# A change to a kernel

A Trainium2 kernel in Tile. Each change is traced through the code before it is run; then its result is given, and at the end why.

## The inputs

From the reference program:

~~~python
D_MODEL = 2048
BATCH = 1
SEQ = 256
DEPTH = 1
MIX_WIDTH = D_MODEL
ATTN_WIDTH = MIX_WIDTH // 2
SSM_WIDTH = MIX_WIDTH - ATTN_WIDTH
HEAD_DIM = 64
N_Q_HEADS = ATTN_WIDTH // HEAD_DIM
KV_RATIO = 8
N_KV_HEADS = N_Q_HEADS // KV_RATIO
KV_DIM = N_KV_HEADS * HEAD_DIM
WINDOW = 128
SSM_GROUP = 16
N_SSM_GROUPS = SSM_WIDTH // SSM_GROUP
STATE = 64
IN_COLS = ATTN_WIDTH + 2 * KV_DIM + SSM_WIDTH
D_FF = ((8 * D_MODEL // 3 + 255) // 256) * 256
CONV_WIDTH = 3
EPS = 1e-6
NEG = -1e30
kernel_name = "hybrid_swa_s5_convffn_sandwich_adaln"
_drawn_inputs = setup_inputs
def setup_inputs(seed: int = 0) -> dict:
    key = jax.random.key(seed)
    ks = jax.random.split(key, 32)
    nrm = jax.random.normal
    G, P, H = N_SSM_GROUPS, STATE, SSM_GROUP
    return {
        "x": nrm(ks[0], (BATCH, SEQ, D_MODEL), jnp.float32),
        "c": nrm(ks[1], (BATCH, D_MODEL), jnp.float32),
        "w_ada": nrm(ks[2], (DEPTH, D_MODEL, 6 * D_MODEL), jnp.float32) * (0.5 * D_MODEL ** -0.5),
        "b_ada": nrm(ks[3], (DEPTH, 6 * D_MODEL), jnp.float32) * 0.02,
        "g_pre_mix": 1.0 + 0.1 * nrm(ks[4], (DEPTH, D_MODEL), jnp.float32),
        "g_post_mix": 1.0 + 0.1 * nrm(ks[5], (DEPTH, D_MODEL), jnp.float32),
        "w_in": nrm(ks[6], (DEPTH, D_MODEL, IN_COLS), jnp.float32) * D_MODEL ** -0.5,
        "attn_sinks": nrm(ks[7], (DEPTH, N_Q_HEADS), jnp.float32),
        "lam_re": -0.5 + 0.01 * nrm(ks[8], (DEPTH, G, P), jnp.float32),
        "lam_im": jnp.pi * jnp.arange(P, dtype=jnp.float32)[None, None, :]
                  + 0.01 * nrm(ks[9], (DEPTH, G, P), jnp.float32),
        "log_step": jax.random.uniform(ks[10], (DEPTH, G), jnp.float32,
                                       minval=math.log(1e-3), maxval=math.log(1e-1)),
        "ssm_b_re": nrm(ks[11], (DEPTH, G, P, H), jnp.float32) * (2 * H) ** -0.5,
        "ssm_b_im": nrm(ks[12], (DEPTH, G, P, H), jnp.float32) * (2 * H) ** -0.5,
        "ssm_c_re": nrm(ks[13], (DEPTH, G, H, P), jnp.float32) * 0.5,
        "ssm_c_im": nrm(ks[14], (DEPTH, G, H, P), jnp.float32) * 0.5,
        "ssm_d": nrm(ks[15], (DEPTH, G, H), jnp.float32),
        "w_glu": nrm(ks[16], (DEPTH, SSM_WIDTH, SSM_WIDTH), jnp.float32) * SSM_WIDTH ** -0.5,
        "g_attn_out": 1.0 + 0.1 * nrm(ks[17], (DEPTH, ATTN_WIDTH), jnp.float32),
        "g_ssm_out": 1.0 + 0.1 * nrm(ks[18], (DEPTH, SSM_WIDTH), jnp.float32),
        "w_out": nrm(ks[19], (DEPTH, MIX_WIDTH, D_MODEL), jnp.float32) * MIX_WIDTH ** -0.5,
        "g_pre_ffn": 1.0 + 0.1 * nrm(ks[20], (DEPTH, D_MODEL), jnp.float32),
        "g_post_ffn": 1.0 + 0.1 * nrm(ks[21], (DEPTH, D_MODEL), jnp.float32),
        "w_up": nrm(ks[22], (DEPTH, D_MODEL, 2 * D_FF), jnp.float32) * D_MODEL ** -0.5,
        "conv_w": nrm(ks[23], (DEPTH, CONV_WIDTH, 2 * D_FF), jnp.float32) * CONV_WIDTH ** -0.5,
        "conv_b": nrm(ks[24], (DEPTH, 2 * D_FF), jnp.float32) * 0.01,
        "w_down": nrm(ks[25], (DEPTH, D_FF, D_MODEL), jnp.float32) * D_FF ** -0.5,
    }
def setup_inputs(seed=0):
    import zlib
    import numpy as np
    out = dict(_drawn_inputs(seed))
    spreads = {}
    factors = {'attn_sinks': 3.227, 'lam_re': 8.0, 'conv_b': 7.389}
    for name, (base, spread) in spreads.items():
        noise = np.random.default_rng([zlib.crc32(name.encode()), seed]).standard_normal(out[name].shape)
        drawn = base * np.exp(spread * noise) if base else spread * noise
        out[name] = __import__('jax').numpy.asarray(drawn.astype(out[name].dtype))
    for name, factor in factors.items():
        out[name] = (out[name] * factor).astype(out[name].dtype)
    return out
~~~

## The kernel

This version passes the check below. Parts that the changes do not touch are left out, as marked.

~~~python
import math
from contextlib import ExitStack
import concourse.bass as bass
import concourse.tile as tile
from concourse import mybir
from concourse._compat import with_exitstack
F32 = mybir.dt.float32
F32R = mybir.dt.float32r
AF = mybir.ActivationFunctionType
ALU = mybir.AluOpType
AX = mybir.AxisListType
PSUM = bass.MemoryType.PSUM
DRAM = bass.MemoryType.DRAM
P = 128
D = 2048
KD = D // P
S = 256
FF = 5632
KF = FF // P
HD = 64
T = 8
NC = S // T
NQ = 32
SH = 16
EPS = 1e-6
NEG = -1e30
LATE = 11
DV = (2, 3)
MAGIC = 12582912.0
TWO_PI = 2.0 * math.pi
TP1 = 6.28125
# ... lines 32 to 42 stand in the diff
               ("g_attn", 8), ("g_ssm", 8), ("sinks", 16), ("lam_re", 32), ("lam_im", 32), ("log_step", 32)):
    C1[_n] = (_off, _w)
    _off += _w
C1W = _off
C1A = C1["lam_re"][0]
def dap(ap, offset, dims):
    return bass.AP(tensor=ap.tensor, offset=ap.offset + offset, ap=[list(d) for d in dims])
@with_exitstack
def decoder_layer(ctx: ExitStack, tc: tile.TileContext, i, out):
    nc = tc.nc
    ctx.enter_context(tc.manual_schedule(engines={mybir.EngineType.SP}))
    V, A, G, PE = nc.vector, nc.scalar, nc.gpsimd, nc.tensor
# ... lines 55 to 67 left out
    const = ctx.enter_context(tc.tile_pool(name="const", bufs=1, reuse_waits="tile"))
    rawp = ctx.enter_context(tc.tile_pool(name="rawp", bufs=6, reuse_waits="tile"))
    keep = ctx.enter_context(tc.tile_pool(name="keep", bufs=1, reuse_waits="tile"))
    dram = ctx.enter_context(tc.tile_pool(name="dram", bufs=1, space=DRAM))
    psum = ctx.enter_context(tc.tile_pool(name="psum", bufs=1, space=PSUM))
    def bank(b, name):
        return psum.tile([P, 512], F32, tag=f"b{b}", name=name)
    cnt = [0]
    def raw(src, cols, name, q=None):
        cnt[0] += 1
        t = rawp.tile([P, 2048], F32, tag="raw", name=f"{name}_{cnt[0]}")
        (q or nc.sync).dma_start(t[:, :cols], src)
        return t
    c1 = const.tile([P, C1A], F32, name="c1")
    nc.sync.dma_start(c1, i["consts"][:, :C1A])
    def col(name):
        o_, w_ = C1[name]
        return c1[:, o_:o_ + w_]
    ident = col("ident")
# ... lines 87 to 92 left out
    stat = const.tile([P, 64], F32, name="stat")
    neg_half = const.tile([P, 2], F32, name="neg_half")
    V.memset(neg_half, -0.5)
    ones = const.tile([P, 32], F32, name="ones")
    V.memset(ones, 1.0)
    sel = const.tile([P, 1], F32, name="sel")
    V.reduce_sum(sel, ident[:, ::32], axis=AX.X)
    csil = const.tile([P, KD], F32, name="csil")
    A.activation(csil, col("cT"), AF.Exp, scale=-1.0)
    V.tensor_scalar_add(csil, csil, 1.0)
    V.reciprocal(csil, csil)
    V.tensor_mul(csil, csil, col("cT"))
    s0 = ExitStack()
    s0.enter_context(tc.manual_schedule(engines={mybir.EngineType.Pool}))
# ... lines 107 to 113 stand in the diff
    bp1 = const.tile([P, 6 * KD], F32, name="bp1")
# ... lines 115 to 128 stand in the diff
    def rstd_of(dst, sums, width, n):
        V.tensor_scalar(dst, sums, 1.0 / n, EPS, ALU.mult, ALU.add)
        G.tensor_tensor(dst, dst, neg_half[:, :width], ALU.pow)
    def act_scale(dst, src, s_):
        A.activation(dst, src, AF.Copy, scale=s_)
    act = ctx.enter_context(tc.tile_pool(name="act", bufs=1, reuse_waits="tile"))
    s1 = ExitStack()
    s1p = ExitStack()
    p1 = s1.enter_context(tc.tile_pool(name="p1", bufs=1, reuse_waits="tile"))
    p2b = s1.enter_context(tc.tile_pool(name="p2b", bufs=1, reuse_waits="tile"))
    p2 = s1p.enter_context(tc.tile_pool(name="p2", bufs=1, reuse_waits="tile", side="right"))
    hT = [act.tile([P, 8, S], F32, tag=f"A{j}", name=f"hT{j}") for j in range(2)]
    xsq = p1.tile([P, 2, D], F32, tag="Z0", name="xsq")
    czd = p2.tile([P, 2048], F32, tag="X", name="czd")
    rbc = czd[:, 1664:1664 + S]
    for tt in range(2):
        V.tensor_tensor_reduce(xsq[:, tt], x0[:, tt], x0[:, tt], 1.0, 0.0, ALU.mult, ALU.add, accum_out=stat[:, tt:tt + 1])
    t1 = p1.tile([P, 4096], F32, tag="Z1", name="t1")
# ... lines 147 to 160 left out
    G.tensor_tensor(edt, e_col, log_dt, ALU.pow)
    rstd_of(stat[:, 2:4], stat[:, 0:2], 2, D)
    for tt in range(2):
        for k in range(0, KD, 4):
            ps = bank(4 + (k // 4) % 2, "ps_xt")
            for kk in range(4):
                PE.transpose(ps[:, kk * P:(kk + 1) * P], x0[:, tt, (k + kk) * P:(k + kk + 1) * P], ident)
            A.copy(hT[k // 8][:, k % 8:k % 8 + 4, tt * P:(tt + 1) * P], ps.rearrange("p (a b) -> p a b", a=4))
    def norm_rows(dst, r, ps):
        for tt in range(2):
            diag = xsq[:, 0, tt * P:(tt + 1) * P]
# ... lines 172 to 183 stand in the diff
    ld_win(0)
    ld_ada(1)
    b_in = tmp1(2, NQ, SH)
    nc.sync.dma_start(b_in, i["ssm_b"])
    b_re, b_im = b_in[:, 0], b_in[:, 1]
    mag, ang, nn, rr, ab, sn, cs = (tmp1(NQ) for _ in range(7))
    dt = edt
    V.tensor_mul(mag, lr, dt)
    G.tensor_tensor(mag, e_col, mag, ALU.pow)
# ... lines 193 to 204 left out
    A.activation(cs, ab, AF.Sin, scale=-1.0, bias=half_pi)
# ... lines 206 to 225 left out
    den, t0, am1, fr, fi = (tmp1(NQ) for _ in range(5))
# ... lines 227 to 271 left out
        ps = bank(7, "ps_wt")
# ... lines 273 to 278 left out
    bd = p2b.tile([P, 2, NQ, 2 * SH], F32, tag="V", name="bd")
    G.memset(bd, 0.0)
    dd = p2.tile([P, 2, 3 * P], F32, tag="s", name="dd", bufs=2)[:, 0, :P].rearrange("p (a b) -> p a b", a=T)
    G.dma_start(dd, i["d_diag"])
    mask = p2.tile([P, 2 * P], F32, name="mask")
    G.dma_start(mask, i["mask"])
    c_in = czd[:, 0:1024].rearrange("p (a b c) -> p a b c", a=2, b=NQ)
    ztmp = czd[:, 1152:1664].rearrange("p (a b c) -> p a b c", a=QN, b=T)
    ld_win(1)
    nc.sync.dma_start(c_in, i["ssm_c"])
    Z = []
    def z_chunk(qc, e=G, ztmp=ztmp):
        if qc == 0:
            Z.extend(p1.tile([P, NQ, T, SH], F32, tag=f"Z{r}", name=f"Z{r}") for r in range(2))
        qs = slice(qc * QN, (qc + 1) * QN)
        pr, pi, pn = (pw[r][:, qs, :T] for r in range(3))
# ... lines 295 to 302 stand in the diff
    def ld_winb(k4):
        wb[k4] = raw(i["w_in_b"][k4], 2048, "winb")
    def proj_a(k, cts):
        hk = hT[k // 8][:, k % 8]
# ... lines 307 to 341 stand in the diff
        for k in range(-1, KD):
            n = k + 1
            if n == 2:
                sv = ExitStack()
                sv.enter_context(tc.manual_schedule(engines={mybir.EngineType.DVE}))
            turn = W_AT.index(k) if k in W_AT else None
            if 1 < n < KD:
# ... lines 349 to 363 stand in the diff
                    w_turn(turn, 0)
                proj_a(k, range(8, 11))
                if turn is not None:
                    w_turn(turn, 1)
                proj_a(k, range(11, 14))
            if n == 2:
                sc_re, sc_im, sc_t = a8[0][:, :, 0], a8[1][:, :, 1], a8[1][:, :, 0]
                G.tensor_copy(sc_re[:, :, 0], pw[0][:, :, T])
                G.tensor_copy(sc_im[:, :, 0], pw[1][:, :, T])
                for m in (1, 2, 4):
                    t = sc_t[:, :, :m]
                    sr = sc_re[:, :, m - 1:m].to_broadcast([P, NQ, m])
                    si = sc_im[:, :, m - 1:m].to_broadcast([P, NQ, m])
                    zr, zi = sc_re[:, :, :m], sc_im[:, :, :m]
                    orr, oi = sc_re[:, :, m:2 * m], sc_im[:, :, m:2 * m]
                    G.tensor_mul(orr, zr, sr)
                    G.tensor_mul(t, zi, si)
                    G.tensor_sub(orr, orr, t)
                    G.tensor_mul(oi, zr, si)
                    G.tensor_mul(t, zi, sr)
                    G.tensor_add(oi, oi, t)
                G.tensor_copy(a8[0][:, :, 1], sc_re)
                G.tensor_scalar_mul(a8[1][:, :, 0], sc_im, -1.0)
            if n in W_AT:
                w_chunk(W_AT.index(n), V)
            if n == W_AT[-1] + 1:
                for g2 in range(2):
                    A.copy(bd[g2 * HD:(g2 + 1) * HD, :, :, g2 * SH:(g2 + 1) * SH], bb[g2 * HD:(g2 + 1) * HD])
                kd = p1.tile([P, P, T], F32, tag="bb", name="kd")
                ztmp2 = kd[:, :P // 2].rearrange("p (a b c) d -> p a b (c d)", a=QN, b=T)
            if n in Z_AT:
                z_chunk(Z_AT.index(n), V, ztmp2)
# ... lines 396 to 404 stand in the diff
        row = dram.tile(list(src.shape), F32, name=f"row_{cnt[0]}")
        nc.gpsimd.dma_start(row, src)
        return row
# ... lines 408 to 414 stand in the diff
    def proj_held(acc, held, tt, n):
        tk = slice(tt * P, (tt + 1) * P)
        half, n2 = n // 2, n % 2
        for _, kk, nk, hi, lo, wh, wl, of in held:
            if of == half:
                for a_, b_, last in ((hi, wh, False), (hi, wl, False), (lo, wh, True)):
                    PE.matmul(acc[tt * 4 + n], lhsT=a_[:, tk], rhs=b_[:, n2 * 512:(n2 + 1) * 512],
                              start=False, stop=(kk == nk - 1 and last))
    def proj_tokens(acc, kk, nk, hi, lo, wh, wl, half, tts=(0, 1)):
        for tt in tts:
            tk = slice(tt * P, (tt + 1) * P)
            for a_, b_, first, last in ((hi, wh, True, False), (hi, wl, False, False), (lo, wh, False, True)):
                for n2 in range(2):
                    PE.matmul(acc[tt * 4 + half * 2 + n2], lhsT=a_[:, tk], rhs=b_[:, n2 * 512:(n2 + 1) * 512],
                              start=(kk == 0 and first), stop=(kk == nk - 1 and last))
    s1m = ExitStack()
    s1m.enter_context(tc.manual_schedule(engines={mybir.EngineType.PE}))
# ... lines 432 to 446 stand in the diff
        pairs.append((ps[:, 2 * P:2 * P + 2], part, vec * KD + m))
    def cols():
        res, part, o = pairs.pop(0)
        ada_cols(part, 2, res)
        A.copy(ada[:, o:o + 2], res)
    accB = []
    def mm_winb(k4, kk):
        if k4 + kk == 0:
            accB.extend(bank(b, f"accB{b}") for b in (5, 6))
        wt = wb[k4]
        k = 4 * k4 + kk
        for ct in range(4):
            PE.matmul(accB[ct // 2][:, (ct % 2) * S:(ct % 2 + 1) * S], lhsT=wt[:, kk * 512 + ct * P:kk * 512 + (ct + 1) * P],
                      rhs=hT[k // 8][:, k % 8], start=(k == 0 and ct % 2 == 0), stop=(k == KD - 1), skip_group_check=True)
    uT = act.tile([P, 2, T, 4, NC], F32, tag="B0", name="uT")
    ud = dram.tile([2, T, SH, 8, 4 * NC], F32, name="ud")
    U = act.tile([P, 2, 8, 4, NC], F32, tag="B1", name="U")
    for b in range(4):
        m4 = 2 * b % 4
        (A.copy if b % 2 == 0 else V.tensor_copy)(
            uT[:, b // 2, ::-1, m4:m4 + 2].rearrange("p j m c -> p m j c"), accA[b].rearrange("p (m c j) -> p m j c", m=2, j=T))
# ... lines 468 to 471 left out
    kT = p2.tile([P, S], F32, name="kT")
    vT = p2.tile([P, 3 * P], F32, tag="pT", name="vT", bufs=2)[:, :S]
    A.copy(kT, accA[4][:, :S])
    A.copy(vT, accA[4][:, S:])
    qT = p2.tile([P, 8, S], F32, tag="X", name="qT")
    def q_tiles(b, e):
        e(qT[:, 2 * b:2 * b + 2].rearrange("p a b -> p (a b)"), (accA[5], accA[6], *accB)[b])
    q_tiles(0, V.tensor_copy)
# ... lines 480 to 493 stand in the diff
            for r in range(2):
                for q4 in range(4):
                    q = (half * 4 + q8) * 4 + q4
                    PE.matmul(ps[q4 * 32:(q4 + 1) * 32, q8 * P:(q8 + 1) * P], lhsT=bd[:, r, q],
                              rhs=Z[r][:, q].rearrange("p a b -> p (a b)"), start=(r == 0), stop=(r == 1),
# ... lines 499 to 511 stand in the diff
    def v_bank(vb):
        ps = bank((2, 3, 4, 7)[vb], "ps_v")
        for b4 in range(4):
            for q4 in range(4):
                q, g2 = vb * 8 + (b4 // 2) * 4 + q4, b4 % 2
                PE.matmul(ps[32 * q4:32 * q4 + 32, b4 * P:(b4 + 1) * P], lhsT=u_of(2 * q + g2),
                          rhs=W[:, q, :, g2 * HD:(g2 + 1) * HD], start=True, stop=True, tile_position=(0, 32 * q4),
                          skip_group_check=True)
        V.tensor_copy(vt(vb).rearrange("p (q r) (g s) -> p q r g s", q=2, g=2),
                      ps.rearrange("p (q g r s) -> p q r g s", q=2, g=2, r=2))
    def v_turn(vb):
        if vb == 0:
            Vs.append(p2b.tile([P, NQ, 2, NC], F32, tag="V", name="Vs"))
        ps = bank((2, 3, 4, 7)[vb], "ps_vtr")
# ... lines 526 to 532 left out
    def scan(n):
        XB = Vs[0].rearrange("p q r (b i) -> p q r b i", b=NB)
        for st in range(steps[0], steps[0] + n):
            if st < NI - 1:
                i_ = st + 1
                s1_, s2_ = st1[:, :, :, :NB], st2[:, :, :, :NB]
                V.tensor_mul(s1_, XB[:, :, :, :, i_ - 1], a8[0][:, :, :, :1].to_broadcast([P, NQ, 2, NB]))
                V.tensor_mul(s2_, XB[:, :, ::-1, :, i_ - 1], a8[1][:, :, :, :1].to_broadcast([P, NQ, 2, NB]))
                V.tensor_add(s1_, s1_, XB[:, :, :, :, i_])
                V.tensor_add(XB[:, :, :, :, i_], s1_, s2_)
            else:
                b_ = st - NI + 2
                c_ = XB[:, :, :, b_ - 1, NI - 1:NI]
                V.tensor_mul(st1, a8[0], c_.to_broadcast([P, NQ, 2, NI]))
                V.tensor_mul(st2, a8[1], c_[:, :, ::-1].to_broadcast([P, NQ, 2, NI]))
                V.tensor_add(st1, st1, st2)
                V.tensor_add(XB[:, :, :, b_], XB[:, :, :, b_], st1)
        steps[0] += n
    X2 = []
    CH = NC // 2
    def x2_half(ch):
        if ch == 0:
            X2.extend(act.tile([P, NQ // 2, 2, 2, NC], F32, tag=t, name=f"X2{t}") for t in ("A0", "B0"))
            for half in range(2):
                G.memset(X2[half], 0.0)
        c0 = max(ch * CH, 1)
        for half in range(2):
            for g2 in range(2):
                rows = slice(g2 * HD, (g2 + 1) * HD)
                (V.tensor_copy if ch and g2 else A.copy)(
                    X2[half][rows, :, :, g2, c0:(ch + 1) * CH],
                    Vs[0][rows, half * 16:half * 16 + 16, :, c0 - 1:(ch + 1) * CH - 1])
    M = []
    def toeplitz():
# ... lines 567 to 573 stand in the diff
        pss[hp] = [bank(((0, 1), (5, 6))[hp > 3 and hp % 2][h2], "ps_s") for h2 in range(2)]
        for qs, ks, os_ in ((slice(0, P), slice(0, P), slice(0, P)), (slice(P, S), slice(0, S), slice(P, 3 * P))):
            for h2 in range(2):
                rows = slice(h2 * HD, (h2 + 1) * HD)
                PE.matmul(pss[hp][h2][:, os_], lhsT=qT[rows, hp, qs], rhs=kT[rows, ks], start=True, stop=True,
                          tile_position=(h2 * HD, 0), skip_group_check=True)
    def att_max(hp):
        if hp > 1 and hp % 3 == 2:
            s_ = prob[hp] = p1.tile([P, 2, 3 * P], F32, tag="bb", name="s_")
        else:
            s_ = prob[hp] = p2.tile([P, 2, 3 * P], F32, tag="s", name="s_", bufs=2)
        st = ast[:, hp]
        for h2 in range(2):
            sink = col("sinks")[:, hp + 8 * h2:hp + 8 * h2 + 1]
            for b, bs in ((0, slice(0, P)), (1, slice(P, 3 * P))):
# ... lines 589 to 595 left out
    def att_norm(hp):
        st, s_ = ast[:, hp], prob[hp]
        V.tensor_add(st[:, :, 2:4], st[:, :, 2:4], st[:, :, 4:6])
        V.reciprocal(st[:, :, 2:4], st[:, :, 2:4])
        for h2 in range(2):
            for b, bs in ((0, slice(0, P)), (1, slice(P, 3 * P))):
                V.tensor_scalar_mul(s_[:, h2, bs], s_[:, h2, bs], st[:, h2, 2 + b:3 + b])
    def pv(hp, heads=(0, 1)):
        s_ = prob[hp]
        pT = pts.setdefault(hp, [])
        for h2 in heads:
            psp = bank((4, 3 if hp < 4 else 4 if hp < 6 else 6)[h2], "ps_p")
            for b in range(3):
                PE.transpose(psp[:, b * P:(b + 1) * P], s_[:, h2, b * P:(b + 1) * P], ident)
            pT.append(p2.tile([P, 3 * P], F32, tag="pT", name="pT", bufs=2))
            A.copy(pT[h2], psp[:, :3 * P])
    def att_out(hp):
        pT = pts.pop(hp)
        o = bank(7, "ps_o")
        for tk, kt, pb, first, last in ((slice(0, P), 0, 0, True, True), (slice(P, S), 0, 1, True, False),
                                        (slice(P, S), 1, 2, False, True)):
            for h2 in range(2):
                rows = slice(h2 * HD, (h2 + 1) * HD)
                PE.matmul(o[rows, tk], lhsT=vtok[:, kt, rows], rhs=pT[h2][:, pb * P:(pb + 1) * P], start=first, stop=last,
                          tile_position=(0, h2 * HD), skip_group_check=True)
        A.copy(qT[:, hp], o[:, :S])
    zys = []
    psy = {}
    def y_mu(yb, n4s=range(4)):
        if yb not in psy:
            psy[yb] = bank((2, 3)[yb % 2], "ps_y")
        for n4 in n4s:
            for g4 in range(4):
                g = 4 * (yb * 4 + n4) + g4
                PE.matmul(psy[yb][32 * g4:32 * g4 + 32, n4 * P:(n4 + 1) * P], lhsT=u_of(g), rhs=M[0][:, g % 8, :, g // 8], start=(n4 == 0),
                          stop=False, tile_position=(0, 32 * g4), skip_group_check=True)
    def y_cx(yb, n4s=range(4)):
        if yb == 0 and n4s[0] == 0:
            zys.append(p2b.tile([P, 2, T, 8, SH], F32, tag="V", name="zy"))
        ps = psy[yb]
        for n4 in n4s:
            n = yb * 4 + n4
            cs_ = slice(n4 * P, (n4 + 1) * P)
            for r in range(2):
                for q2 in range(2):
                    q = 2 * n + q2
                    PE.matmul(ps[HD * q2:HD * q2 + HD, cs_], lhsT=X2[q // 16][:, q % 16, r].rearrange("p a b -> p (a b)"),
                              rhs=Z[r][:, q].rearrange("p a b -> p (a b)"), start=False, stop=(r == 1),
                              tile_position=(0, HD * q2), skip_group_check=True)
    def y_block(yb, n4s=range(4)):
        y_mu(yb, n4s)
        y_cx(yb, n4s)
    def y_out(yb):
        ps = psy.pop(yb)
        n8 = (yb % 2) * 4
        V.tensor_copy(zys[0][:, yb // 2, :, n8:n8 + 4].rearrange("p j n h -> p n j h"),
                      ps.rearrange("p (n j h) -> p n j h", n=4, j=T))
    zTs = []
    def z_part(n):
        if n == 0:
            zTs.append(act.tile([P, 2, 4, NC, T], F32, tag="A1", name="zT"))
        zT = zTs[0]
        ps = bank(n % 2, "ps_z")
        for jj in range(4):
# ... lines 660 to 668 stand in the diff
            third.append(p2.tile([P, 2, 3 * P], F32, tag="s", name="s_sq", bufs=2).rearrange("p a b -> p (a b)"))
        sq_sum, scr = third[0][:, :S], third[0][:, S:2 * S]
        if m == 0:
            G.tensor_mul(sq_sum, qT[:, m], qT[:, m])
        else:
            G.tensor_mul(scr, qT[:, m], qT[:, m])
            G.tensor_add(sq_sum, sq_sum, scr)
    mh = [None, None]
    ml = [None, None]
    def sum_rows(ps, sq, m=0, first=None, last=None):
        first = m == 0 if first is None else first
        last = m == 7 if last is None else last
        for tt in range(2):
            PE.matmul(ps[:, tt:tt + 1], lhsT=sq[:, tt * P:(tt + 1) * P], rhs=ones[:, :1], start=(first and tt == 0),
                      stop=last, skip_group_check=True)
    def att_highs(m0, m1):
        if m0 == 0:
            mh[0] = [pz.tile([P, S], F32R, tag=f"mh{m}", name="mh0") for m in range(8)]
        for m in range(m0, m1):
            A.activation(mh[0][m], qT[:, m], AF.Copy, scale=col("g_attn")[:, m:m + 1])
    def att_lows(m0, m1):
        if m0 == 0:
            ml[0] = act.tile([P, 8, S], F32R, tag="A0", name="ml0")
        for m in range(m0, m1):
            V.scalar_tensor_tensor(ml[0][:, m], qT[:, m], col("g_attn")[:, m:m + 1], mh[0][m].bitcast(F32), ALU.mult,
                                   ALU.subtract)
    def B(k4, *kks):
        for kk in kks:
# ... lines 697 to 709 stand in the diff
    pv(0)
    B(0, 2)
# ... lines 712 to 802 stand in the diff
    att_out(4)
    att_norm(6)
# ... lines 805 to 821 stand in the diff
    s2 = ExitStack()
    hilo = ctx.enter_context(tc.tile_pool(name="hilo", bufs=5, reuse_waits="tile"))
    hilox = s2.enter_context(tc.tile_pool(name="hilox", bufs=3, reuse_waits="tile"))
    pz = s2.enter_context(tc.tile_pool(name="pz", bufs=1, reuse_waits="tile"))
    nhl = [0]
    def hl(src, name, last=False, e="av"):
# ... lines 828 to 831 left out
        split(h, l, src, e)
        return h, l
    outs_, out_w = [], {}
    def ld_out():
        outs_.append(raw(i["w_out"][len(outs_)], 2048, "wout"))
    def out_hl(n):
        out_w[n // 2, n % 2] = hl(outs_[n // 2][:, (n % 2) * 1024:(n % 2 + 1) * 1024], "wout")
    ssm = act.tile([P, 8, S], F32, tag="B1", name="ssm")
    nrm = const.tile([P, 4, 2], F32, name="nrm")
    psg = {}
    def glu_mm(ct, ks=range(8)):
        if ct not in psg:
            psg[ct] = bank((0, 4, 2, 3)[ct % 4], "ps_g")
# ... lines 845 to 852 stand in the diff
    att_out(6)
    glu_mm(1)
# ... lines 855 to 872 stand in the diff
        if ct < 4:
            att_highs(2 * ct, 2 * ct + 2)
            att_lows(2 * ct, 2 * ct + 2)
        if ct == 4:
            psq_a = bank(1, "psq_a")
# ... lines 878 to 882 left out
        A.activation(sqs[ct], ssm[:, ct], AF.Square)
        if 0 < ct < 7:
            G.tensor_add(sqs[0], sqs[0], sqs[ct])
        for n in ((0,), (1, 2), (3,))[ct - 5] if ct > 4 else ():
            out_hl(n)
    p3 = s2.enter_context(tc.tile_pool(name="p3", bufs=1, reuse_waits="tile"))
    TAIL = 3
    acc = [bank(b, f"mix{b}") for b in range(6)]
    held = []
# ... lines 892 to 908 left out
    for tt in range(2):
        diags.append(p3.tile([P, P], F32, tag="diag", name="diag", bufs=2))
        V.tensor_scalar_mul(diags[tt], ident, nrm[:, 3, tt:tt + 1])
    out_proj(2, 0)
    ps = bank(6, "r_ssm")
# ... lines 914 to 923 left out
    def ssm_half(m):
        for mm in (m, m + 1):
            V.scalar_tensor_tensor(ssm[:, mm], ssm[:, mm], col("g_ssm")[:, mm:mm + 1], r_ssm, ALU.mult, ALU.mult)
            mh[1].append(pz.tile([P, S], F32R, tag=f"mh{mm}", name="mh1"))
            split(mh[1][mm], ml[1][:, mm], ssm[:, mm])
    G1 = None
    nw = 9
    for k in range(3, KD):
        while len(outs_) < min(k + 3, KD):
            ld_out()
            if late_ada:
                ld()
        while nw < min(2 * k + 6, 2 * KD):
            out_hl(nw)
            nw += 1
        out_proj(k, 0)
        out_proj(k, 1)
        if 3 < k < 8:
# ... lines 942 to 948 stand in the diff
            V.tensor_add(g1c, ada[:, GT_M * KD:(GT_M + 1) * KD], bp1[:, GT_M * KD:(GT_M + 1) * KD])
            V.tensor_mul(g1c, g1c, col("g_post_mix"))
            G1 = []
        elif G1 is not None and len(G1) == 0 and k > 6:
            G1 = [dram.tile([P, KD], F32, name="g1_row")]
            nc.sync.dma_start(G1[0], g1c)
        elif G1 is not None and len(G1) == 1:
            G1.append(p3.tile([P, D], F32, name="G1"))
            nc.sync.dma_start(G1[1], dap(G1[0], 0, [[0, P], [1, D]]))
    G1 = G1[1]
    ld(len(late_ada))
    while ada_in:
        do()
    V.tensor_add(scale[:, 1], ada[:, SC_F * KD:(SC_F + 1) * KD], bp1[:, SC_F * KD:(SC_F + 1) * KD])
    V.tensor_mul(scale[:, 1], scale[:, 1], col("g_pre_ffn"))
# ... lines 964 to 978 left out
    def add_bank(tt, n, prod, dst, o):
        sl = slice(n * 512, (n + 1) * 512)
        V.scalar_tensor_tensor(dst[:, tt, sl], prod[:, sl], stat[:, o + 5:o + 6], x1[:, tt, sl], ALU.mult, ALU.add)
    def finish_rows(pool, tt, acc, Gr, dst, o, eps, store):
        cnt[0] += 1
        prod = rawp.tile([P, D], F32, tag="raw", name=f"prod_{cnt[0]}")
# ... lines 985 to 990 left out
        for n in range(4):
            if n < DV[tt]:
                add_bank(tt, n, prod, dst, o)
            else:
                sl = slice(n * 512, (n + 1) * 512)
# ... lines 996 to 1001 left out
    prods = [rawp.tile([P, D], F32, tag="raw", name=f"prod{tt}") for tt in range(2)]
# ... lines 1003 to 1005 left out
        for kk in range(4):
# ... lines 1007 to 1016 left out
    def up_mm(f, vg, parts):
        ps = bank((2 * f + vg) % 6, "ps_u")
        for half in range(2):
            wh, wl = parts[half]
            for k in range(8):
                kk, ks = half * 8 + k, slice(k * P, (k + 1) * P)
# ... lines 1023 to 1088 left out
    ps = bank(6, "ps_rn")
# ... lines 1090 to 1094 left out
    p4 = ctx.enter_context(tc.tile_pool(name="p4", bufs=1, reuse_waits="tile"))
    rbc = p4.tile([P, S], F32, name="rbc")
    A.copy(rbc, ps[:, :S])
    s1m.close()
    V, A, G = free
# ... lines 1100 to 1108 left out
    def up_tile(f, vg, y):
        n_ = 2 * f + vg + 2
        if 2 < n_ < 2 * KF:
            ups.append(hl_up(n_ // 2, n_ % 2))
        ps = up_mm(f, vg, ups.pop(0)) if f else early[vg]
        u = p4.tile([P, S], F32, tag=f"y{vg}", name="u", bufs=3)
        A.copy(u, ps[:, S:])
        V.tensor_add(u, u, ps[:, :S])
        if f < LATE:
            V.tensor_mul(u, u, rbc)
        w_ = cw[:, vg, f]
        A.activation(y, u[:, :S], AF.Identity, scale=w_[:, 2:3], bias=w_[:, 3:4])
        V.scalar_tensor_tensor(y[:, 1:], u[:, :S - 1], w_[:, 1:2], y[:, 1:], ALU.mult, ALU.add)
        V.scalar_tensor_tensor(y[:, 2:], u[:, :S - 2], w_[:, 0:1], y[:, 2:], ALU.mult, ALU.add)
    def norm_h2(m):
        t = ffa[:, LATE + m]
        h, l = h2_of(m)
        V.tensor_add(t, h.bitcast(F32), l.bitcast(F32))
# ... lines 1127 to 1133 stand in the diff
    def shift_cols(part, res, m):
        ada_cols(part, 2, res)
        o = SH_F * KD + m
        V.tensor_add(shift[:, 1, m:m + 2], res, col("bT")[:, o:o + 2])
    def add_shift():
        for m in range(KD):
            h, l = h2_of(m)
            t, s_ = ffa[:, LATE + m], shift[:, 1, m:m + 1]
            A.activation(h, t, AF.Identity, bias=s_)
            V.scalar_tensor_tensor(l, t, s_, h.bitcast(F32), ALU.add, ALU.subtract)
    def late_sum(n):
        f, vg = LATE - 1 - n // 2, n % 2
        t = raw(i["w_up_t"][f, vg], 2048, "wupt")
        V.tensor_tensor_reduce(t, t, shbc[0], 1.0, 0.0, ALU.mult, ALU.add, accum_out=rlate[:, vg, f:f + 1])
# ... lines 1148 to 1155 left out
    for f in range(KF):
        if f == LATE:
            add_shift()
        for vg in range(2):
# ... lines 1160 to 1167 left out
            if n < 2 * LATE:
# ... lines 1169 to 1172 left out
                elif n < KD:
                    shift_cols(*shp)
                    if n == KD - 1:
# ... lines 1176 to 1179 left out
                        shbc.append(row_bcast(to_row(shr), keep.tile([P, D], F32, tag="cbc", name="shbc")))
# ... lines 1181 to 1189 left out
    held = []
# ... lines 1191 to 1199 left out
            G2 = row_bcast(to_row(g2c), act.tile([P, D], F32, tag="A0", name="G2"))
# ... lines 1201 to 1215 left out
def _layout(x, c, w_ada, b_ada, g_pre_mix, g_post_mix, w_in, attn_sinks, lam_re, lam_im, log_step, ssm_b_re, ssm_b_im,
# ... lines 1217 to 1221 left out
    def cols(v):
        return v.reshape(-1, P).T
    def rows(v):
        return v.reshape(P, KD)
    def state(v):
        return v.reshape(NQ, 2, HD).transpose(1, 2, 0).reshape(P, NQ)
    pair = np.concatenate([np.concatenate([np.arange(HD) + h * HD for h in (m, m + 8)]) for m in range(8)])
    feat = np.arange(1024).reshape(8, 8, SH).transpose(0, 2, 1).reshape(-1)
    zfeat = (np.arange(2)[:, None, None, None] * 32 + np.arange(4)[None, :, None, None]
             + np.arange(8)[None, None, :, None] * 4) * SH + np.arange(SH)
    zfeat = zfeat.reshape(-1)
    parts = {
        "cT": c[0].reshape(P, KD), "ident": np.eye(P, dtype=f32),
        "bT": np.concatenate([(rows if v in (GT_M, GT_F) else cols)(b_ada[0][v * D:(v + 1) * D]) for v in range(6)], axis=1),
        "g_pre_mix": cols(g_pre_mix[0]),
        "g_pre_ffn": cols(g_pre_ffn[0]), "g_post_mix": rows(g_post_mix[0]), "g_post_ffn": rows(g_post_ffn[0]), "g_attn": cols(g_attn_out[0][pair]),
        "g_ssm": cols(g_ssm_out[0][zfeat]), "sinks": np.broadcast_to(attn_sinks[0][None], (P, 16)),
        "lam_re": state(lam_re[0]), "lam_im": state(lam_im[0]),
        "log_step": state(np.broadcast_to(log_step[0][:, None], (64, HD))),
# ... lines 1241 to 1252 stand in the diff
    a["w_in_a"] = np.concatenate([wu, wk, wv, wq[:, :512]], axis=1).reshape(KD, P, 1792)
    def state4(v):
        return v.reshape(NQ, 2, HD, SH).transpose(1, 2, 0, 3).reshape(P, 1, NQ, SH)
    a["ssm_b"] = np.concatenate([state4(v) for v in (ssm_b_re[0], ssm_b_im[0])], axis=1)
    a["ssm_c"] = np.concatenate([state4(v.transpose(0, 2, 1)) for v in (ssm_c_re[0], ssm_c_im[0])], axis=1)
    d = np.zeros((64, SH, SH), f32)
    d[:, np.arange(SH), np.arange(SH)] = ssm_d[0]
    a["d_diag"] = d.reshape(T, P, SH).transpose(1, 0, 2)
    a["w_in_b"] = wq[:, 512:].reshape(4, 4, P, 512).transpose(0, 2, 1, 3).reshape(4, P, 2048)
    qi, kj = np.arange(P)[:, None], np.arange(P)[None, :]
    own, prev = np.where(kj <= qi, 0.0, NEG), np.where(kj > qi, 0.0, NEG)
    a["mask"] = np.concatenate([prev, own], axis=1).astype(f32)
    wg = w_glu[0][zfeat][:, zfeat]
    a["w_glu"] = wg.reshape(8, P, 4, 2, P).transpose(2, 1, 3, 0, 4).reshape(4, P, 2048)
    rows = np.concatenate([pair, 1024 + zfeat])
# ... lines 1268 to 1288 left out
~~~

## The check

Each version is built for the chip and then run in the instruction-level simulator with its race detector on. The run must end, and the outputs must be finite and agree with the reference within bounds. A version can fail by a data race, a semaphore race, a deadlock, NaN or inf, wrong values, a read of memory that it has not written, or a refusal by the build. The simulator fills memory that was never written with NaN and refuses most reads of bytes that still belong to an earlier tile. Tile gives a tile its slot at its first write; tiles of one tag take their slots in the order in which the code first writes them, while other ready work may be reordered; a deadlock over slots is found when the kernel is built. The race detector takes semaphore waits and drains, with what follows from them, as order. Queue order serves between TensorE's matmuls and transposes, except in the row-tile case below; on another engine it does not order a compute instruction's write after an earlier compute instruction's read, whatever the distance. It also counts as data races, when nothing orders them, two engines on one PSUM bank and 32-partition quadrant, reads included; two matmuls from different row tiles of one tiling mode into one bank and quadrant; and two Pool instructions in which different Q7 cores both read or both write the same 16 partitions, the cores being counted from each operand's start partition. A wait on an engine's compute instruction covers its earlier compute instructions. Most reads of SBUF or PSUM bytes last written under another tensor's name are refused, padding included.

## Change 1, to the kernel above

~~~diff
--- before.py
+++ after.py
@@ -32,11 +32,9 @@
 TP2 = 0.0019350051879882812
 TP3 = TWO_PI - TP1 - TP2
 SH_M, SC_M, GT_M, SH_F, SC_F, GT_F = range(6)
-PAIRS = [((SC_M, m), (SH_M, m)) for m in range(KD)]
-PAIRS += [((v, m), (v, m + 1)) for v, n in ((GT_M, KD), (SC_F, 4), (SH_F, KD)) for m in range(0, n, 2)]
-PAIR = {p: n for n, p in enumerate(PAIRS)}
-SINGLES = [(v, m) for v in (SC_F, GT_F) for m in range(KD) if not any((v, m) in p for p in PAIRS)]
-SINGLE = {g: n for n, g in enumerate(SINGLES)}
+W_AT = (2, 3, 4, 5, 6, 7, 8, 9)
+Z_AT = (10, 11, 12, 13, 14)
+ON_PE = {(v, m) for v, n in ((SH_M, KD), (GT_M, 10), (SH_F, KD)) for m in range(n)} | {(SC_M, m) for m in (0, 1, *Z_AT)}
 C1 = {}
 _off = 0
 for _n, _w in (("cT", 16), ("ident", 128), ("bT", 96), ("g_pre_mix", 16), ("g_pre_ffn", 16), ("g_post_mix", 16), ("g_post_ffn", 16),
@@ -107,7 +105,7 @@
     after = []
     ada = const.tile([P, 6 * KD], F32, name="ada")
     def ada_granule(vec, m, cbc):
-        return ada_sum(vec, m, raw(i["w_ada"][SINGLE[vec, m]], 2048, f"ada{vec}"), cbc)
+        return ada_sum(vec, m, raw(i["w_ada"][vec, m], 2048, f"ada{vec}"), cbc)
     def ada_sum(vec, m, t, cbc):
         dst = ada[:, vec * KD + m:vec * KD + m + 1]
         return nc.vector.tensor_tensor_reduce(t, t, cbc, 1.0, 0.0, ALU.mult, ALU.add, accum_out=dst)
@@ -115,14 +113,13 @@
     V.tensor_scalar_add(bp1, col("bT"), 1.0)
     shift = const.tile([P, 2, KD], F32, name="shift")
     scale = const.tile([P, 2, KD], F32, name="scale")
-    def ld_pair(*p):
-        return [raw(i["w_adap"][PAIR[p], hh], 2048, f"ada{p[0][0]}") for hh in range(2)]
     def ada_mm(ts, ps):
-        for kc in range(KD):
-            j = kc % 4
-            PE.matmul(ps[32 * j:32 * j + 32, :2 * P], lhsT=csil[:, kc:kc + 1].to_broadcast([P, 32]),
-                      rhs=ts[kc // 8][:, kc % 8 * 2 * P:(kc % 8 + 1) * 2 * P], start=(kc < 4), stop=(kc >= KD - 4),
-                      tile_position=(0, 32 * j), skip_group_check=True)
+        for v, t in enumerate(ts):
+            for kc in range(KD):
+                j = kc % 4
+                PE.matmul(ps[32 * j:32 * j + 32, v * P:(v + 1) * P], lhsT=csil[:, kc:kc + 1].to_broadcast([P, 32]),
+                          rhs=t[:, kc * P:(kc + 1) * P], start=(kc < 4), stop=(kc >= KD - 4), tile_position=(0, 32 * j),
+                          skip_group_check=True)
     def ada_cols(part, n, dst):
         for v in range(n):
             PE.matmul(dst[:, v:v + 1], lhsT=part[:, v * P:(v + 1) * P], rhs=sel, start=True, stop=True, skip_group_check=True)
@@ -172,12 +169,23 @@
             V.tensor_scalar_mul(diag, ident, r[:, tt:tt + 1])
             PE.matmul(ps[:, tt * P:(tt + 1) * P], lhsT=ones[:, :1].to_broadcast([P, P]), rhs=diag, start=True, stop=True)
         A.copy(dst, ps[:, :S])
-    norm_rows(rbc, stat[:, 2:4], bank(7, "ps_rn"))
+    norm_rows(rbc, stat[:, 2:4], bank(6, "ps_rn"))
+    x_place = keep.tile([P, 2, D], F32, tag="x", name="x_place")
+    kdz = x_place[:, 0]
+    cbc = [x_place[:, 1]]
+    cdiag = xsq[:, 1]
+    for kc in range(KD):
+        A.activation(cdiag[:, kc * P:(kc + 1) * P], ident, AF.Copy, scale=csil[:, kc:kc + 1])
+    def c_part(n):
+        ps, sl = bank(7, "ps_c"), slice(n * 512, (n + 1) * 512)
+        PE.matmul(ps, lhsT=ones[:, :1].to_broadcast([P, P]), rhs=cdiag[:, sl], start=True, stop=True)
+        A.copy(cbc[0][:, sl], ps)
     KZ = (T - 1) * SH * T
-    kdd = dram.tile([P, KZ + P * T], F32, name="kdd")
-    adaA, winA = {}, {}
+    md = dram.tile([T, P, P * T], F32, name="md")
+    scA, shA, winA = {}, {}, {}
     def ld_ada(k):
-        adaA[k] = ld_pair((SC_M, k), (SH_M, k))
+        scA[k] = raw(i["w_ada"][SC_M, k], 2048, "scm")
+        shA[k] = raw(i["w_ada"][SH_M, k], 2048, "shm")
     def ld_win(k):
         winA[k] = raw(i["w_in_a"][k], 1792, "win")
     ld_ada(0)
@@ -295,8 +303,6 @@
         cr_, ci_ = c_in[:, 0, qs], c_in[:, 1, qs]
         cmul(Z[0][:, qs], bp(pr), bp(pi), bm(cr_), bm(ci_), ALU.subtract, ztmp, e)
         cmul(Z[1][:, qs], bp(pn), bp(pr), bm(cr_), bm(ci_), ALU.subtract, ztmp, e)
-    W_AT = (2, 3, 4, 5, 6, 7, 8, 9)
-    Z_AT = (10, 11, 12, 13, 14)
     Z_AT_G = (10, 11, 12)
     accA = [bank(b, f"accA{b}") for b in range(7)]
     wb = {}
@@ -307,35 +313,52 @@
         for ct in cts:
             PE.matmul(accA[ct // 2][:, (ct % 2) * S:(ct % 2 + 1) * S], lhsT=winA[k][:, ct * P:(ct + 1) * P], rhs=hk,
                       start=(k == 0 and ct % 2 == 0), stop=(k == KD - 1), skip_group_check=True)
-    late_ada = [g for g in SINGLES if g[0] == SC_F]
-    late_pairs = [p for p in PAIRS if p[0][0] == GT_M or p[0] in ((SC_F, 0), (SC_F, 2))]
+    late_ada = [(v, m) for v in (GT_M, SC_F) for m in range(KD) if (v, m) not in ON_PE]
+    late_pairs = [(GT_M, m) for m in range(KD) if (GT_M, m) in ON_PE]
     ada_in, pair_in = [], []
     def ld(n=1):
         for vec, m in late_ada[:n]:
-            ada_in.append((vec, m, raw(i["w_ada"][SINGLE[vec, m]], 2048, f"ada{vec}")))
+            ada_in.append((vec, m, raw(i["w_ada"][vec, m], 2048, f"ada{vec}")))
         del late_ada[:n]
     def ldp():
-        p = late_pairs.pop(0)
-        pair_in.append((p[0], ld_pair(*p)))
+        for vec, m in late_pairs[:2]:
+            pair_in.append((vec, m, raw(i["w_ada"][vec, m], 2048, f"ada{vec}")))
+        del late_pairs[:2]
     scn = keep.tile([P, D], F32, tag="cbc", name="scn")
     a8 = [scn[:, r * 512:(r + 1) * 512].rearrange("p (q r i) -> p q r i", q=NQ, r=2) for r in range(2)]
     adap = {}
+    loads = "p d w p w p w d p d d w d p d d d d d g g g g d d".split()
+    def pump(n=1):
+        for what in loads[:n]:
+            {"w": lambda: ld_winb(len(wb)), "p": ldp, "d": ld, "g": ld_glu}[what]()
+        del loads[:n]
+    wg_ = []
+    def ld_glu():
+        wg_.append(raw(i["w_glu"][len(wg_)], 2048, "wglu"))
     def ada_part(n):
         ps = bank(7, "ps_ada")
-        ada_mm(adaA.pop(n), ps)
-        part = p2.tile([P, 3 * P], F32, tag="pT", name="part", bufs=2)[:, :2 * P]
+        sc, sh = scA.pop(n), shA.pop(n)
+        if (SC_M, n) in ON_PE:
+            ts = [sh, sc]
+        else:
+            ts = [sh]
+            ada_sum(SC_M, n, sc, cbc[0])
+        ada_mm(ts, ps)
+        w = len(ts) * P
+        part = p2.tile([P, 3 * P], F32, tag="pT", name="part", bufs=2)[:, :w]
         with tc.high_priority():
-            A.copy(part, ps[:, :2 * P])
-        adap[n] = ps, part
+            A.copy(part, ps[:, :w])
+        adap[n] = ps, part, len(ts)
     def h_col(n):
-        ps, part = adap.pop(n)
-        res = ps[:, 2 * P:2 * P + 2]
-        ada_cols(part, 2, res)
+        ps, part, nt = adap.pop(n)
+        res = ps[:, 2 * P:2 * P + nt]
+        ada_cols(part, nt, res)
         with tc.high_priority():
             hk = hT[n // 8][:, n % 8]
-            V.tensor_scalar(scale[:, 0, n:n + 1], res[:, 0:1], bp1[:, SC_M * KD + n:SC_M * KD + n + 1],
+            sc = res[:, 1:2] if nt > 1 else ada[:, SC_M * KD + n:SC_M * KD + n + 1]
+            V.tensor_scalar(scale[:, 0, n:n + 1], sc, bp1[:, SC_M * KD + n:SC_M * KD + n + 1],
                             col("g_pre_mix")[:, n:n + 1], ALU.add, ALU.mult)
-            V.tensor_add(shift[:, 0, n:n + 1], res[:, 1:2], col("bT")[:, SH_M * KD + n:SH_M * KD + n + 1])
+            V.tensor_add(shift[:, 0, n:n + 1], res[:, 0:1], col("bT")[:, SH_M * KD + n:SH_M * KD + n + 1])
             V.scalar_tensor_tensor(hk, hk, scale[:, 0, n:n + 1], rbc, ALU.mult, ALU.mult)
             A.activation(hk, hk, AF.Identity, bias=shift[:, 0, n:n + 1])
     with tc.manual_schedule(engines={mybir.EngineType.PE}):
@@ -349,15 +372,24 @@
                 ld_ada(n)
                 ld_win(n)
             if k == 0:
-                proj_a(k, range(9))
+                c_part(0)
+                proj_a(k, range(5))
+                c_part(1)
+                proj_a(k, range(5, 9))
+            elif k == 1:
+                c_part(3)
+                proj_a(k, range(2))
             if n < KD:
                 ada_part(n)
             if k > 0:
-                proj_a(k, range(5))
+                proj_a(k, range(2 if k == 1 else 0, 5))
             elif k == 0:
-                proj_a(k, range(9, 14))
+                proj_a(k, range(9, 13))
             if n < KD:
                 h_col(n)
+            if k == 0:
+                c_part(2)
+                proj_a(k, range(13, 14))
             if k > 0:
                 proj_a(k, range(5, 8))
                 if turn is not None:
@@ -396,9 +428,7 @@
             if n in Z_AT_G:
                 z_chunk(len(Z_AT) + Z_AT_G.index(n))
             if n == KD - 1:
-                ld_winb(0)
-                ldp()
-                ld_winb(1)
+                pump(4)
         sv.close()
     def to_row(src):
         cnt[0] += 1
@@ -408,7 +438,7 @@
     def row_bcast(row, dst):
         nc.gpsimd.dma_start(dst, dap(row, 0, [[0, P], [1, D]]))
         return dst
-    c_row = to_row(csil)
+    c_row = to_row(cbc[0][:1, :])
     def split(hi, lo, src, e="av"):
         (A.copy if e[0] == "a" else V.tensor_copy)(hi, src)
         (V if e[1] == "v" else G).tensor_sub(lo, src, hi.bitcast(F32))
@@ -432,15 +462,16 @@
     free = V, A, G
     V, A, G = (in_order(e) for e in free)
     after.extend((V, A, G))
-    cbc = []
     def do():
         after[0].no_earlier(ada_sum(*ada_in.pop(0), cbc[0]))
+        pump()
     parts = const.tile([P, 3, 2 * P], F32, tag="pw", name="parts")
     pairs, npair = [], [0]
     def pair():
-        (vec, m), ts = pair_in.pop(0)
+        (vec, m, t0), (_, _, t1) = pair_in.pop(0), pair_in.pop(0)
         ps = bank(7, "ps_ada")
-        ada_mm(ts, ps)
+        ada_mm((t0, t1), ps)
+        pump()
         part = parts[:, npair[0] % 3]
         npair[0] += 1
         A.copy(part, ps[:, :2 * P])
@@ -480,14 +511,12 @@
     q_tiles(1, A.copy)
     for half in range(2):
         nc.sync.dma_start(U[:, half].rearrange("p g m c -> p g (m c)"), ud[half].rearrange("j h g x -> (j h) g x"))
-    ldp()
     vtok = p2.tile([P, 2, P], F32, name="vtok")
     def v_tok():
         ps = bank(4, "ps_vt")
         for tt in range(2):
             PE.transpose(ps[:, tt * P:(tt + 1) * P], vT[:, tt * P:(tt + 1) * P], ident)
         A.copy(vtok.rearrange("p a b -> p (a b)"), ps[:, :2 * P])
-    kdz = []
     def k_half(half):
         ps = bank((7, 0)[half], "ps_k")
         for q8 in range(4):
@@ -499,13 +528,13 @@
                               tile_position=(0, 32 * q4), skip_group_check=True)
         hs = slice(half * 4, half * 4 + 4)
         if half == 0:
-            kdz.append(keep.tile([P, 2, D], F32, tag="x", name="kdz")[:, 0])
-            G.memset(kdz[0][:, :KZ], 0.0)
-        kk = kdz[0][:, KZ:KZ + P * T].rearrange("p (x o) -> p x o", o=T)
+            G.memset(kdz[:, :KZ], 0.0)
+        kk = kdz[:, KZ:KZ + P * T].rearrange("p (x o) -> p x o", o=T)
         A.copy(kk[:, :, hs].rearrange("p x o -> p o x"), ps.rearrange("p (o x) -> p o x", o=4))
         V.tensor_add(kk[:, :SH, hs], kk[:, :SH, hs], dd[:, hs].rearrange("p o x -> p x o"))
         if half:
-            nc.gpsimd.dma_start(kdd, kdz[0][:, :KZ + P * T])
+            for n in range(T):
+                nc.gpsimd.dma_start(md[n], kdz[:, n * SH * T:n * SH * T + P * T])
     Vs = []
     def vt(vb):
         return W[:, vb * 8:vb * 8 + 2].rearrange("p a b c -> p (a b) c")
@@ -567,7 +596,7 @@
         M.append(p1.tile([P, 8, P, 8], F32, tag="WM", name="M"))
         for g in range(8):
             nc.gpsimd.dma_start(M[0][:, g].rearrange("p x o -> p (x o)"),
-                                dap(kdd, g * SH * (KZ + P * T), [[SH * T, T], [KZ + P * T, SH], [1, P * T]]))
+                                dap(md, g * SH * P * T, [[P * P * T, T], [P * T, SH], [1, P * T]]))
     ast = p2.tile([P, 8, 2, 6], F32, name="ast")
     pss, prob, pts = {}, {}, {}
     def att_scores(hp):
@@ -660,9 +689,6 @@
             PE.transpose(ps[:, jj * P:(jj + 1) * P], zys[0][:, n // 2, (n % 2) * 4 + jj].rearrange("p a b -> p (a b)"), ident)
         A.activation(zT[:, n // 2, :, :, (n % 2) * 4:(n % 2) * 4 + 4].rearrange("p a c j -> p (a c) j"),
                      ps.rearrange("p (j m) -> p m j", j=4), AF.Gelu_apprx_tanh)
-    wg_ = []
-    def ld_glu():
-        wg_.append(raw(i["w_glu"][len(wg_)], 2048, "wglu"))
     third = []
     def att_square(m):
         if m == 0:
@@ -697,13 +723,14 @@
             mm_winb(k4, kk)
     k_half(0)
     att_scores(0)
+    B(0, 0)
+    pair()
     att_max(0)
-    B(0, 0)
     k_half(1)
     v_tok()
-    pair()
     B(0, 1)
     cols()
+    do()
     att_norm(0)
     for vb in range(4):
         v_bank(vb)
@@ -712,91 +739,82 @@
     for vb in range(4):
         v_turn(vb)
     toeplitz()
-    ld_winb(2)
     att_scores(1)
     att_max(1)
+    B(0, 3)
+    pump()
+    scan(2)
     pair()
-    B(0, 3)
-    scan(2)
+    B(1, 0)
     cols()
-    ldp()
-    B(1, 0)
+    att_norm(1)
     att_out(0)
-    att_norm(1)
     scan(2)
     pv(1)
     att_scores(2)
     B(1, 1, 2)
-    ldp()
     att_max(2)
     scan(2)
-    pair()
     B(1, 3)
-    cols()
-    ld_winb(3)
-    B(2, 0)
+    pump()
     att_out(1)
     att_norm(2)
     scan(2)
-    B(2, 1)
+    B(2, 0)
     pv(2)
     att_scores(3)
-    ldp()
+    B(2, 1)
+    pair()
     att_max(3)
     scan(2)
-    pair()
     B(2, 2)
     cols()
+    att_out(2)
     B(2, 3)
-    att_out(2)
+    pump()
     att_norm(3)
     x2_half(0)
     x2_half(1)
-    cbc.append(row_bcast(c_row, keep.tile([P, D], F32, tag="cbc", name="cbc")))
-    ldp()
+    do()
+    pv(3)
+    y_mu(0)
+    B(3, 0)
     pair()
-    B(3, 0)
+    do()
+    B(3, 1)
     cols()
-    pv(3)
-    B(3, 1)
-    pair()
-    ldp()
+    y_mu(1)
     B(3, 2)
-    cols()
-    y_mu(0)
     att_out(3)
+    do()
     B(3, 3)
-    ldp()
-    pair()
-    q_tiles(2, A.copy)
-    q_tiles(3, V.tensor_copy)
+    pump()
     y_cx(0)
     y_out(0)
-    cols()
-    y_mu(1)
-    att_scores(4)
+    q_tiles(2, A.copy)
+    q_tiles(3, A.copy)
+    do()
     y_cx(1)
     y_out(1)
+    att_scores(4)
     att_scores(5)
+    pair()
     att_max(4)
-    ldp()
-    pair()
+    do()
     y_block(2, (0, 1))
+    cols()
     att_max(5)
-    cols()
     att_scores(6)
     att_norm(4)
     pv(4, (0,))
+    do()
     y_block(2, (2, 3))
     y_out(2)
     pv(4, (1,))
     att_norm(5)
-    ldp()
-    ld_glu()
-    pair()
+    do()
     z_part(0)
     y_block(3, (0, 1))
-    cols()
     att_max(6)
     att_scores(7)
     pv(5, (0,))
@@ -805,17 +823,14 @@
     z_part(1)
     y_block(3, (2, 3))
     y_out(3)
-    ld_glu()
+    do()
     att_max(7)
     pv(5, (1,))
-    pair()
-    ld_glu()
-    ld()
     zf = zTs[0].rearrange("p n m c j -> p (n m) (c j)")
     z_part(2)
-    cols()
+    att_norm(7)
+    do()
     z_part(3)
-    att_norm(7)
     pv(6)
     att_out(5)
     s1.close()
@@ -845,8 +860,6 @@
         for k in ks:
             PE.matmul(psg[ct][:, :S], lhsT=wg_[ct // 2][:, (ct % 2 * 8 + k) * P:(ct % 2 * 8 + k + 1) * P], rhs=zf[:, k],
                       start=(k == 0), stop=(k == 7))
-    ld_glu()
-    ld()
     glu_mm(0, range(4))
     pv(7)
     glu_mm(0, range(4, 8))
@@ -855,18 +868,17 @@
     att_out(7)
     psq = bank(7, "psq_s")
     sqs = {}
+    pump(2)
     for ct in range(8):
-        if ct > 1:
-            glu_mm(ct)
-        if ct in (1, 3, 5, 6, 7):
-            ld_out()
-        if ct in (1, 3):
-            ld()
+        if ct < 6:
+            glu_mm(ct + 2)
         sg = pz.tile([P, S], F32, tag="sg", name="sg", bufs=2)
         A.activation(sg, psg.pop(ct)[:, :S], AF.Sigmoid)
         V.tensor_mul(ssm[:, ct], sg, zf[:, ct])
-        if ct in (0, 1, 3, 4):
+        if ct < 2:
             do()
+        for _ in range((1, 1, 0, 1, 0, 2, 0, 0)[ct]):
+            ld_out()
         sqs[ct] = pz.tile([P, S], F32, tag="sq0" if ct == 0 else "sq", name="sqs", bufs=1 if ct == 0 else 2)
         for m in {0: (0, 1, 2), 1: (3, 4, 5), 2: (6, 7)}.get(ct, ()):
             att_square(m)
@@ -942,7 +954,7 @@
             ssm_half(2 * k - 8)
         if ada_in:
             do()
-        if k == 5:
+        if k == 13:
             x1 = ld_x("x1")
         if G1 is None:
             g1c = p3.tile([P, KD], F32, name="g1c")
@@ -1127,7 +1139,7 @@
         V.tensor_mul(t, t, rbc)
     def shift_pair(m):
         ps = bank(7, "ps_ada")
-        ada_mm(ld_pair((SH_F, m), (SH_F, m + 1)), ps)
+        ada_mm([raw(i["w_ada"][SH_F, m + v], 2048, "ada") for v in range(2)], ps)
         part = parts[:, m // 2 % 3]
         A.copy(part, ps[:, :2 * P])
         return part, ps[:, 2 * P:2 * P + 2], m
@@ -1241,12 +1253,13 @@
     }
     a["consts"] = np.concatenate([parts[n] for n in C1], axis=1)
     a["x"] = x[0].reshape(2, P, D).transpose(1, 0, 2)
-    def granule(v, m):
-        w = w_ada[0][:, v * D:(v + 1) * D]
-        return w[:, m::KD] if v in (GT_M, GT_F) else w[:, m * P:(m + 1) * P]
-    a["w_adap"] = np.array([np.concatenate([granule(*g).reshape(P, KD, P) for g in p], axis=2).reshape(P, 2, D).transpose(1, 0, 2)
-                            for p in PAIRS])
-    a["w_ada"] = np.array([granule(*g).T for g in SINGLES])
+    ga = []
+    for v in range(6):
+        for m in range(KD):
+            w = w_ada[0][:, v * D:(v + 1) * D]
+            w = (w[:, m::KD] if v in (GT_M, GT_F) else w[:, m * P:(m + 1) * P]).reshape(P, KD, P)
+            ga.append((w if (v, m) in ON_PE else w.transpose(2, 1, 0)).reshape(P, D))
+    a["w_ada"] = np.array(ga).reshape(6, KD, P, D)
     w = w_in[0]
     wq, wk, wv, wu = w[:, :1024][:, pair], w[:, 1024:1152], w[:, 1152:1280], w[:, 1280:]
     wu = wu[:, feat]
~~~

### Trace

1. Hunks in order.
   - `PAIRS`/`SINGLES` give way to `ON_PE`; `W_AT` and `Z_AT` move to module level.
   - `ada_granule` indexes `i["w_ada"][vec, m]`; `ada_mm` takes one [P, 2048] tile per granule.
   - `norm_rows` moves to bank 6. `x_place` (keep, tag "x") holds `kdz` and `cbc`; `cdiag` is `xsq[:, 1]`; `c_part` uses bank 7. DRAM `md` replaces `kdd`.
   - `loads`/`pump` order the raw loads; `ada_part`/`h_col` handle one or two granules; `c_part` calls enter the k loop.
   - `c_row` is stored from `cbc`. `do` and `pair` pump.
   - `k_half` and `toeplitz` use `md`. The main sequence is reordered.
   - `glu_mm` runs two tiles ahead; `x1` loads at k == 13; `shift_pair` and `_layout` follow the new layout.

2. Layout. An `ON_PE` granule is stored as [p, kc, col], so `t[:, kc * P:(kc + 1) * P]` pairs with `csil[:, kc]`. The others are `w.transpose(2, 1, 0)`: row col, column kc*128+p. `cdiag` column kc*128+p holds csil[p, kc] on row p, and a ones matmul puts that value on every partition. `cbc` therefore has the same column order. GT_M keeps `w[:, m::KD]` in both forms. `c_row` from `cbc[0][:1, :]` is 2048 elements in that order, so a later broadcast would match too. Values agree.

3. `ada_mm` flags. `start=(kc < 4)` now occurs once per v. Does v = 1 clear v = 0's bits? It does, but v is the outer loop, so v = 0's sixteen matmuls are finished. The Trainium skill (PSUM) states that `first_mm` clears bits and not data. All four positions are (0, 32j), so no different row tiles meet.

4. `h_col`. With two granules `ts = [sh, sc]`, so `res[:, 0:1]` is the shift and `res[:, 1:2]` the scale. With one, `res` has one column and the scale comes from `ada[:, SC_M * KD + n]`, written by `ada_sum` for n = 2..9 and 15. The set has SC_M 0, 1, 10..14 on the PE. `part[:, :w]` is read over exactly nt*P columns.

5. `c_part` order. The first reader of `cbc` is `ada_part(2)` at k = 1. Calls: parts 0 and 1 at k = 0 before `ada_part(1)`, part 2 after `h_col(1)`, part 3 at the top of k = 1. All four precede it. Bank 7: `ps_ada` for n = 1 is live from `ada_part(1)` to `h_col(1)`, and no `c_part` lies between. `proj_a` coverage: k = 0 gives 0-5, 5-9, 9-13, 13; k = 1 gives 0-2, 2-5, 5-8, 8-11, 11-14. All 14 are done once. ct 12 starts bank 6 and ct 13 follows with start off. `ps_rn` in bank 6 is copied out before `accA[6]` is first written.

6. `cdiag` lives in `xsq` (tag Z0). The next Z0 tile in view is `Z[0]`, first written at n = 10, long after `c_part(3)`. The diag of `norm_rows` uses `xsq[:, 0]`. Whether the omitted `tmp1` touches `xsq` is not visible; the adjacent `t1` of 4096 columns is a separate tile.

7. `x_place`. Its first write must wait for the earlier holder of tag "x". The x0 transposes and sums are all issued earlier. `kdz` spans 896+1024 = 1920 of 2048 columns, disjoint from `cbc`. `md[n]` takes columns n*128 to n*128+1024, ending at 1920 for n = 7. `toeplitz` reads md[n][g*16+h, :], which is kdz[g*16+h, n*128+x], exactly the old `kdd` element. Every element of `md` is written before it is read.

8. Raw slots (bufs=6). Does any load need a slot whose consumer comes later? In the prelude the order is sc, sh, win per n; sh_n is index 3n+1 and needs index 3n-5, sh_{n-2}, already used. Afterwards, numbering from 1: p 1,2; d 3; w 4; p 5,6; w 7; p 8,9; w 10; d 11; p 12,13; d 14, 15; w 16; d 17; p 18,19; d 20-24; g 25-28; d 29, 30.
   - `pump(4)` loads 1-6, their slots freed by sc14 through win15.
   - First `pair()` uses 1,2, then loads 7. `do()` uses 3, then loads 8,9. `B(0, 3)` ends 4, then 10.
   - Second `pair()` uses 5,6, then 11. `B(1, 3)` ends 7, then 12,13.
   - Third `pair()` uses 8,9, then 14. `B(2, 3)` ends 10, then 15. `do()` uses 11, then 16.
   - `B(3, 0)` finds w3 = 16 loaded. Fourth pair 12,13, then 17; do 14, then 18,19; do 15, then 20; `B(3, 3)` ends 16, then 21.
   - do 17, then 22; fifth pair 18,19, then 23; do 20, then 24; dos 21-24 bring glu 25-28.
   - `pump(2)` brings 29, 30, needing 23 and 24.
   Apart from load 6, whose predecessor win15 is read by `proj_a(15)` in the next trip, which needs nothing behind that load, each predecessor is consumed before its successor is loaded, so there is no slot cycle.

9. Output weights. Load 31 (ct 0) is written after glu 25's last use, `glu_mm(1)`; 32 after 26's, `glu_mm(3)` at ct 1; 33 after 27's, `glu_mm(5)` at ct 3; 34 and 35 at ct 5 after 28's, `glu_mm(7)`, and 29's, the `do()` at ct 0. The `psg` banks (0, 4, 2, 3) hold three at most with the two-ahead order; `glu_mm(4)` takes bank 0 after ct 0's Sigmoid.

10. `x1` takes `x_place`'s slot at k == 13. Is a `do()` left after it? `late_ada` has 6 GT_M + 16 SC_F = 22. `loads` has 12 d's; the main sequence has ten `do()` calls and ct 0, 1 two more, so the backlog entering k = 3 is zero. Ten remain. The printed `ld_out` counts sum to 5, so k = 3..12 each give one `ld_out`, one `ld` and one `do`. The tenth `do` is at k = 12, one trip early. `ld(len(late_ada))` and `while ada_in` then find nothing. At k == 5 x1 would have been too early; k == 13 is consistent. A hidden later use of `cbc[0]` would break this; those lines are left out, and the retained `c_row` can supply a new broadcast.

11. GT_M completeness. `g1c` at k = 3 needs 16 columns: ten come from five `pair`/`cols` couples, six from the first six `do()` calls. Complete.

12. Banks in the reordered sequence. `att_max(0)` is before `k_half(1)`'s bank 0. Each `pair()` to `cols()` span has no `att_out`, `k_half(0)` or other bank 7 use. `y_mu(1)` in bank 3 follows `pv(3)`, which also uses bank 3. `q_tiles(2)` and `q_tiles(3)` read banks 5 and 6 before `att_scores(5)`. `x2_half` takes A0 (hT0) while the remaining `B(3, …)` calls read hT1 only. `scan(2)` still appears five times.

13. Weighing. No fault follows from the printed lines. The riskiest new access is the `cbc` read in the last `do()` against `x1` in the same slot; `if k == 13:` with the ten SC_F sums ending at k = 12 closes it. The residual doubt is in omitted users of `cbc` and `xsq`. The forecast is a pass.

Verdict before the run: it passes the check (chance of passing: 86 in 100).

### Result

The version passed the check. It also gave the right result on a Trainium2 chip.

## Why change 1 passed

A near version deadlocked:

~~~text
DeadlockException: Deadlock detected!
Tile X2A0_1946 (needed by I-1948, InstMemset from kernel.py::58) is waiting for a slot of tag 'A0' of pool 'act' (bufs=1); all of that tag's slots are held by hT0_107.
Tile ps_o_1732 (needed by I-1733, InstMatmult from kernel.py::648) is waiting for a slot of tag 'b7' of pool 'psum' (bufs=1); all of that tag's slots are held by ps_ada_1696.
Tile ada2_62_1813 (needed by I-1814, InstDMACopy from kernel.py::77) is waiting for a slot of tag 'raw' of pool 'rawp' (bufs=6); all of that tag's slots are held by ada2_57_1532, ada2_58_1534, ada2_60_1729, ada2_61_1811, winb_56_1462, winb_59_1686.
[cut]
~~~

From that version to this one:

~~~diff
--- before.py
+++ after.py
@@ -746,8 +746,8 @@
     scan(2)
     pair()
-    att_out(0)
     B(1, 0)
     cols()
     att_norm(1)
+    att_out(0)
     scan(2)
     pv(1)
~~~

The place where the near version broke is bank 7. `pair()` takes it as `ps_ada` and its last use is in `cols()`, where `ada_cols` writes `res`, a slice of that bank, and `A.copy` reads it. The psum pool has `bufs=1`, and PE is under `manual_schedule`, so its matmuls stay in written order. Any other bank 7 tile first written between the two calls therefore waits for a slot that only a later PE instruction can free.

The near version wrote `pair()`, `att_out(0)`, `B(1, 0)`, `cols()`. Its message names the pair: `ps_o_1732` waits for `b7`, held by `ps_ada_1696`. The other two lines follow from it. `X2A0_1946` needs hT0, which `B(1, 0)` and the rest of `B(1, ...)` still read; `ada2_62_1813` is load 13 in step 8's numbering, needing the slot of `winb_56_1462`, also read by the blocked `B(1, ...)`.

Here `att_out(0)` stands after `cols()` and `att_norm(1)`. The other four spans hold only banks other than 7: `k_half(1)` uses 0, `v_tok` 4, `y_block(2, (0, 1))` 2. The rule comes from the code's tags, order and the message.

The trace in hindsight. The forecast was right. Step 12 decided it: "Each `pair()` to `cols()` span has no `att_out`, `k_half(0)` or other bank 7 use", true of all five spans. Step 8 recounts exactly: 25 entries, 30 loads, 13 needing the slot of 7, as the near message's names confirm. Step 13 ranked the `x1` slot as riskiest instead of bank 7, though step 12 had closed it. Steps 6 and 10 rested on left-out lines (`tmp1`, later `cbc` users, other `ld_out` calls); the pass, in the simulator and on the chip, settles those doubts for this version.

To carry over. When PE work under `manual_schedule` is reordered, list for each one-slot PSUM tag the first write and last use of every tile, and check that no other tile of that tag is first written on PE between them where that last use is on PE, or depends on PE work, written after that first write.
